# A change to a kernel

A Trainium2 kernel in raw Bass. Each change is traced through the code before it is run; then its result is given, and at the end why.

## The inputs

From the reference program:

~~~python
D_MODEL = 1024
BATCH = 1
SEQ = 1024
DEPTH = 1
DEC_BATCH = 1
DEC_SEQ = 64
PAST_LEN = 2048
CHUNK = 64
D_RNN = 1024
N_RNN_HEADS = 16
RNN_BLOCK = D_RNN // N_RNN_HEADS
CONV_W = 4
LRU_C = 8.0
N_HEADS = 16
HEAD_DIM = 64
D_ATTN = N_HEADS * HEAD_DIM
Q_BLOCK = 128
N_GROUPS = 4
EXPERTS_PER_GROUP = 8
N_EXPERTS = N_GROUPS * EXPERTS_PER_GROUP
TOP_K = 2
D_EXPERT = 512
MOE_BLOCK = 128
EPS = 1e-6
NEG_INF = -1e30
D_IN = 2 * D_RNN + 3 * D_ATTN + N_HEADS + 2 * D_MODEL
SPLIT_POINTS = (D_RNN, 2 * D_RNN, 2 * D_RNN + D_ATTN, 2 * D_RNN + 2 * D_ATTN, 2 * D_RNN + 3 * D_ATTN,
                2 * D_RNN + 3 * D_ATTN + N_HEADS, 2 * D_RNN + 3 * D_ATTN + N_HEADS + D_MODEL)
kernel_name = "hawk_fox_hier_moe_stream_step"
~~~

The reference program's inputs, by name, type and shape:

~~~text
x_prompt: float32 [1, 1024, 1024]
x_sample: float32 [1, 64, 1024]
cache_k: float32 [1, 1, 2048, 16, 64]
cache_v: float32 [1, 1, 2048, 16, 64]
cache_logf: float32 [1, 1, 2048, 16]
state_conv: float32 [1, 1, 3, 1024]
state_rglru: float32 [1, 1, 1024]
norm1_g: float32 [1, 1024]
w_in: float32 [1, 1024, 7184]
conv_w: float32 [1, 4, 1024]
conv_b: float32 [1, 1024]
w_a: float32 [1, 16, 64, 64]
b_a: float32 [1, 1024]
w_x: float32 [1, 16, 64, 64]
b_x: float32 [1, 1024]
lru_lambda: float32 [1, 1024]
b_f: float32 [1, 16]
q_norm_g: float32 [1, 64]
k_norm_g: float32 [1, 64]
w_rnn_out: float32 [1, 1024, 1024]
w_attn_out: float32 [1, 1024, 1024]
w_o: float32 [1, 1024, 1024]
norm2_g: float32 [1, 1024]
w_route_group: float32 [1, 1024, 4]
b_route_group: float32 [1, 4]
w_route_expert: float32 [1, 1024, 32]
b_route_expert: float32 [1, 32]
w_gate_e: float32 [1, 32, 1024, 512]
w_up_e: float32 [1, 32, 1024, 512]
w_down_e: float32 [1, 32, 512, 1024]
~~~

## The kernel

This version passes the check below. Parts that the changes do not touch are left out, as marked.

~~~python
import concourse.bass as bass
from concourse import mybir
from contextlib import ExitStack
F32 = mybir.dt.float32
F32R = mybir.dt.float32r
BF16 = mybir.dt.bfloat16
I32 = mybir.dt.int32
U32 = mybir.dt.uint32
ALU = mybir.AluOpType
ACT = mybir.ActivationFunctionType
X_AXIS = mybir.AxisListType.X
P = 128
D = 1024
KT = D // P
T_PROMPT, T_SAMPLE, PAST = 1024, 64, 2048
# ... lines 16 to 20 left out
BANK = 512
# ... lines 22 to 25 left out
HEADS, HD = 16, 64
# ... lines 27 to 29 left out
GROUPS, PER_GROUP = 4, 8
EXPERTS = GROUPS * PER_GROUP
F_EXP = 512
FT = F_EXP // P
TOP_K = 2
CAP = 96
OVER_MAX = TOP_K * T_ALL // CAP
BLOCKS_MAX = (EXPERTS + OVER_MAX + 1) // 2 * 2
SLOTS = BLOCKS_MAX * CAP
# ... lines 39 to 47 left out
class Chain:
    def __init__(self, eng, sem, base=0):
        self.eng, self.sem, self.base, self.n = eng, sem, base, 0
    def __call__(self, ins, tell=None):
# ... lines 52 to 54 left out
        if tell is not None:
# ... lines 56 to 58 left out
def alone(eng, g):
    eng.sem_inc(g.apart, 1)
# ... lines 61 to 67 left out
def log1p_steps(nc, chain, out, z, s, s2, acc):
    v = nc.vector
    chain(v.tensor_scalar(s, z, 2.0, None, ALU.add))
# ... lines 71 to 73 left out
    chain(v.tensor_scalar(acc, s2, 1.0 / 17.0, 1.0 / 15.0, ALU.mult, ALU.add))
    for k in (13, 11, 9, 7, 5, 3, 1):
        chain(v.tensor_tensor(acc, acc, s2, ALU.mult))
        chain(v.tensor_scalar(acc, acc, 1.0 / k, None, ALU.add))
    chain(v.scalar_tensor_tensor(out, acc, 2.0, s, ALU.mult, ALU.mult))
LOG1P_STEPS = 5 + 14 + 1
def normalize(nc, g):
    with ExitStack() as ctx:
        sb = lambda name, shape, dt=F32: ctx.enter_context(nc.sbuf_tensor(name, shape, dt))
# ... lines 83 to 100 left out
        with nc.Block() as block:
# ... lines 102 to 117 left out
            def _(act):
                def round_tile(t):
                    act.wait_ge(xT_taken, t + 1)
                    nc.scalar.copy(g.xh[:, :, t * P:(t + 1) * P], scaled[:, t % 2, :, :]).then_inc(xh_ready, 1)
# ... lines 122 to 136 left out
            def _(pool):
# ... lines 138 to 144 left out
                chain(nc.gpsimd.affine_select(out=g.before[:, :], in_=g.ones[:, :], compare_op=ALU.is_gt, fill=0.0,
# ... lines 146 to 166 left out
            def _(dve):
# ... lines 168 to 178 left out
                for t in range(NT):
                    dve.wait_ge(sq_ready, t + 1)
                    chain(nc.vector.tensor_scalar(rstd[:, t:t + 1], ss[:, t:t + 1], 1.0 / D, EPS, ALU.mult, ALU.add))
# ... lines 182 to 193 left out
def forget_gates(nc, g):
    with ExitStack() as ctx:
        sb = lambda name, shape, dt=F32: ctx.enter_context(nc.sbuf_tensor(name, shape, dt))
# ... lines 197 to 215 left out
        with nc.Block() as block:
# ... lines 217 to 264 left out
            def _(act):
                act.wait_ge(f_loaded, 48)
                nc.scalar.copy(wf_parts[0][:, :, :], w_f[:, :, :]).then_inc(wf_rounded, 1)
                act.wait_ge(fT_ready, 1)
                nc.scalar.copy(f_T[:, :], new_ps[:, 0:T_PAD]).then_inc(fT_taken, 1)
                for n in range(3):
                    act.wait_ge(g.w_loaded[n], 16)
                    nc.scalar.copy(g.w_parts[0][:, :, n * P:(n + 1) * P], g.w_raw[n % 2][:, :, :]).then_inc(g.w_rounded, 1)
                act.wait_ge(e_asked, 1)
                nc.scalar.activation(e[:, :], e[:, :], ACT.Exp).then_inc(e_ready, 1)
                nc.scalar.copy(c_parts[:, 2, :], ones_row[:, 0:T_PROMPT]).then_inc(c_split, 1)
                act.wait_ge(sums_ready, 1)
                nc.scalar.copy(c_parts[:, 0, :], neg_c_p[:, :]).then_inc(c_split, 1)
                nc.scalar.copy(cs_parts[:, 0, :], neg_c_s[:, :]).then_inc(c_split, 1)
            @block.vector
            def _(dve):
# ... lines 281 to 286 left out
                chain(v.tensor_tensor(z[:, 0:F].rearrange("p (t h) -> p t h", h=HEADS),
                                      f_ps[:, 0:F].rearrange("p (t h) -> p t h", h=HEADS),
                                      b_f[:, :].unsqueeze(1).to_broadcast([P, NT, HEADS]), ALU.add))
# ... lines 290 to 308 left out
def recurrent(nc, g):
    GATE_UNITS = 2 * len(CHUNKS)
    Y_CLEARS = 3
    Y_ROWS = (SLOTS - (EXPERTS - 1) * CAP) // (KT * Y_CLEARS)
    assert Y_ROWS <= P and Y_ROWS * Y_CLEARS * KT == SLOTS - (EXPERTS - 1) * CAP
    with ExitStack() as ctx:
        sb = lambda name, shape, dt=F32: ctx.enter_context(nc.sbuf_tensor(name, shape, dt))
# ... lines 316 to 321 left out
        H = CONV_W - 1
# ... lines 323 to 342 left out
        with nc.Block() as block:
# ... lines 344 to 380 left out
            def _(pool):
                nc.gpsimd.memset(zrows[:, :], 0.0).then_inc(zrows_ready, 1)
                pool.wait_ge(zrows_ready, 1)
                with pool.Fori(0, KT) as c:
                    pool.wait_ge(ux_ready, c + 1)
                    alone(pool, g)
                    for j in range(Y_CLEARS):
                        pool.dma_start(g.slot_y[bass.ds(c * (Y_CLEARS * Y_ROWS) + ((EXPERTS - 1) * CAP + j * Y_ROWS), Y_ROWS), :],
# ... lines 389 to 427 left out
            def _(act):
                def round_x(c):
                    act.wait_ge(x_loaded, c * 16 + 16)
                    nc.scalar.copy(wx_split[0][:, :, :], w_x[:, :, :]).then_inc(x_rounded, 1)
                def round_g(c):
                    act.wait_ge(g_loaded, c * 16 + 16)
                    nc.scalar.copy(wg_split[0][:, :, :], w_g[:, :, :]).then_inc(g_rounded, 1)
                def step(c, more):
# ... lines 436 to 438 left out
                    chain(nc.scalar.copy(conv_in[:, H:H + 2 * THIRD].rearrange("p (j t) -> p j t", t=THIRD), ux_ps[:, 0:2, 0:THIRD]))
                    chain(nc.scalar.copy(conv_in[:, H + 2 * THIRD:H + T_PROMPT], ux_ps[:, 2, 0:T_PROMPT - 2 * THIRD]))
                    chain(nc.scalar.copy(conv_in[:, 2 * H + T_PROMPT:], ux_ps[:, 2, T_PROMPT - 2 * THIRD:T_ALL - 2 * THIRD]))
                    for j in range(H):
                        at = H + T_PROMPT + j
                        chain(nc.scalar.copy(conv_in[:, at:at + 1], vec(V_HIST + j)), conv_ready if j == H - 1 else None)
                    if more:
                        round_x(c + 1)
                    else:
                        act.wait_ge(g.gate_loaded, KT * 16 + 16)
                        nc.scalar.copy(wx_split[0][:, :, :], w_x[:, :, :]).then_inc(g.gate_rounded, 1)
# ... lines 450 to 477 left out
            def _(dve):
# ... lines 479 to 489 left out
                def step(c, more):
# ... lines 491 to 494 left out
                    for dst, n, src in parts:
                        chain(v.tensor_scalar(u_sb[:, dst:dst + n], conv_in[:, src + H:src + H + n], vec(V_CONV + H),
                                              vec(V_CONVB), ALU.mult, ALU.add))
                    for j in range(H):
                        for dst, n, src in parts:
                            chain(v.scalar_tensor_tensor(u_sb[:, dst:dst + n], conv_in[:, src + j:src + j + n],
                                                         vec(V_CONV + j), u_sb[:, dst:dst + n], ALU.mult, ALU.add))
# ... lines 502 to 513 left out
                    chain(v.scalar_tensor_tensor(v_sb[:, :], v_sb[:, :], 1.0, th_sb[:, :], ALU.add, ALU.mult), var_ready)
# ... lines 515 to 518 left out
                    chain(v.tensor_tensor_scan(h_sb[:, 0:T_PROMPT], a_sb[:, 0:T_PROMPT], i_sb[:, 0:T_PROMPT], 0.0,
                                               ALU.mult, ALU.add))
                    chain(v.tensor_tensor_scan(h_sb[:, T_PROMPT:T_ALL], a_sb[:, T_PROMPT:T_ALL], i_sb[:, T_PROMPT:T_ALL],
                                               vec(V_H0), ALU.mult, ALU.add))
                    for n, at in enumerate((T_PROMPT - 1, T_ALL - 1)):
                        chain(v.tensor_copy(tails[:, 2 * H + n, bass.ds(c, 1)], h_sb[:, at:at + 1]))
# ... lines 525 to 537 left out
def project(nc, g, sems, call, branch, w_out, gate_col, add, tag):
    with ExitStack() as ctx:
        sb = lambda name, shape, dt=F32: ctx.enter_context(nc.sbuf_tensor(tag + name, shape, dt))
# ... lines 541 to 549 left out
        before = call * KT
# ... lines 551 to 556 left out
        with nc.Block() as block:
            @block.sync
            def _(sp):
# ... lines 560 to 565 left out
                for k in range(KT):
                    if k == 2 * (1 - call):
                        sp.wait_ge(g_split, before + 1)
                        load_p(0)
                    sp.dma_start(b_raw[:, k, :], branch[k]).then_inc(b_loaded[load_of(k)], 16)
                with sp.Fori(0, KT - 1) as c:
                    sp.wait_ge(p_split, before + c + 1)
                    alone(sp, g)
                    load_g(c + 1)
                    sp.wait_ge(g_split, before + c + 2)
# ... lines 576 to 581 left out
            def _(pe):
# ... lines 583 to 591 left out
                def gate(c):
                    pe.wait_ge(g_split, before + c + 1)
                    pe.wait_ge(sig_ready, before + c + 1)
                    one_product(gate_ps, wg_split, (g.xh, g.xl)).then_inc(gate_ready, 1)
                def proj(c):
                    pe.wait_ge(p_split, before + c + 1)
                    pe.wait_ge(proj_taken, before + c + 1)
                    for k in range(KT):
                        pe.wait_ge(b_split, before + k + 1)
# ... lines 601 to 611 left out
            def _(act):
                def round_g(c):
                    act.wait_ge(g_loaded, (before + c) * 16 + 16)
                    nc.scalar.copy(wg_split[0][:, :, :], w_raw[:, :, :]).then_inc(g_rounded, 1)
                def round_p(c):
                    act.wait_ge(p_loaded, (before + c) * 16 + 16)
                    nc.scalar.copy(wp_split[0][:, :, :], w_raw[:, :, :]).then_inc(p_rounded, 1)
                def step(c, more):
                    act.wait_ge(gate_ready, before + c + 1)
                    act.wait_ge(b_split, before + KT)
                    act.wait_ge(proj_taken, before + c + 1)
                    nc.scalar.activation(thirds(sig[:, :]), gate_ps[:, :, 0:THIRD], ACT.Sigmoid).then_inc(sig_ready, 1)
                    if more:
                        round_g(c + 1)
                        act.wait_ge(proj_ready, before + c + 1)
                        round_p(c + 1)
                    elif call == 0:
                        act.wait_ge(g.x_loaded, 16)
                        nc.scalar.copy(wg_split[0][:, :, :], w_raw[:, :, :]).then_inc(g.x_rounded, 1)
                if call == 0:
                    round_g(0)
                for k in range(KT):
# ... lines 634 to 636 left out
                    nc.scalar.copy(b_parts[0][:, k, :], b_raw[:, k, :]).then_inc(b_rounded, 1)
# ... lines 638 to 641 left out
            def _(dve):
                v = nc.vector
                def rest_g(c):
                    dve.wait_ge(g_rounded, before + c + 1)
                    v.tensor_tensor(wg_split[1][:, :, :], w_raw[:, :, :], wg_split[0][:, :, :], ALU.subtract).then_inc(g_split, 1)
                def rest_p(c):
                    dve.wait_ge(p_rounded, before + c + 1)
                    v.tensor_tensor(wp_split[1][:, :, :], w_raw[:, :, :], wp_split[0][:, :, :], ALU.subtract).then_inc(p_split, 1)
                V_STEPS = 2 if add else 1
                def step(c, more):
# ... lines 652 to 657 left out
                    dve.wait_ge(proj_ready, before + c + 1)
                    dve.wait_ge(sig_ready, before + c + 2)
                    m = g.mT[:, bass.ds(c, 1), 0:T_WIDE].rearrange("p o t -> p (o t)")
                    if add:
                        chain(v.tensor_tensor(thirds(sig[:, :]), thirds(sig[:, :]), proj_ps[:, :, 0:THIRD], ALU.mult))
                        chain(v.tensor_tensor(m, m, sig[:, :], ALU.add), proj_taken)
# ... lines 664 to 670 left out
                for k in range(KT):
                    if k == 2 * (1 - call):
                        rest_p(0)
                    dve.wait_ge(b_rounded, before + k + 1)
# ... lines 675 to 678 left out
def attend(nc, g):
# ... lines 680 to 724 left out
    with ExitStack() as ctx:
        sb = lambda name, shape, dt=F32: ctx.enter_context(nc.sbuf_tensor(name, shape, dt))
# ... lines 727 to 733 left out
        high = sb("qk_high", [P, 2, 2, T_PROMPT], F32R)
        cross = sb("qk_cross", [P, 2, 2, T_PROMPT], F32R)
        q_s, k_s = sb("q_s", [P, P]), sb("k_s", [P, T_SAMPLE])
        which, c_past, c_tail = sb("which", [4, P], F32R), sb("c_past", [4, PAST], F32R), sb("c_tail", [4, T_SAMPLE], F32R)
# ... lines 738 to 769 left out
        high_ready, cross_ready, copy_ready = ([sem(f"{n}_ready{h}") for h in range(2)] for n in ("high", "cross", "copy"))
# ... lines 771 to 778 left out
        with nc.Block() as block:
# ... lines 780 to 837 left out
            def _(pool):
                po = nc.gpsimd
                def load_c(p, h):
                    pool.dma_start(high[HD:HD + 3, h, 1, :], g.c_rows[bass.ds(p * 2 + h, 1)].rearrange("o r t -> (o r) t"))\
                        .then_inc(c_loaded[h], 16)
                def load_c_stream(p):
                    for r in range(2):
                        src = g.c_stream[r, bass.ds(p * 2, 2), :]
                        pool.dma_start(c_past[2 * r:2 * r + 2, :], src[:, 0:PAST]).then_inc(cs_loaded, 16)
                        pool.dma_start(c_tail[2 * r:2 * r + 2, :], src[:, PAST:]).then_inc(cs_loaded, 16)
# ... lines 848 to 860 left out
                def copy_high(p, h, c):
# ... lines 862 to 864 left out
                    po.tensor_copy(cross[0:HD, h, 0, cols], high[0:HD, h, 0, cols]).then_inc(copy_ready[h], 1)
# ... lines 866 to 872 left out
                pool.dma_start(g.which[:, :].rearrange("r c -> (r c)").unsqueeze(0), high[0:1, 1, 1, 0:BANK]).then_inc(which_stored, 16)
# ... lines 874 to 925 left out
            def _(pe):
# ... lines 927 to 945 left out
                def max_chunk(n):
# ... lines 947 to 950 left out
                    last = te.matmul(max_ps[:, 0:w], high[0:HD + 2, h, 0, t * P:(t + 1) * P], high[0:HD + 2, h, 1, c0:c0 + w],
# ... lines 952 to 977 left out
                def step(i, ahead):
# ... lines 979 to 984 left out
                    def score(s):
# ... lines 986 to 1000 left out
                        te.matmul(out[:, 0:q1 - q0], high[0:HD + 3, h, 1, j * P:(j + 1) * P], high[0:HD + 3, h, 0, q0:q1],
# ... lines 1002 to 1140 left out
            def _(act):
                sc = nc.scalar
                def take_tile(p, t, acc, first=False):
                    act.wait_ge(qkv_ready, p * NT + t + 1)
                    alone(act, g)
                    sc.copy(v_next[:, t, :], acc[:, 2 * P:QKV]).then_inc(tile_taken, 1)
                    sc.copy(qk_sb[:, t, :, :], acc[:, 0:2 * P].rearrange("p (n d) -> p n d", n=4)).then_inc(tile_taken, 1)
# ... lines 1148 to 1152 left out
                    sc.activation(squares[:, :, :], qk_sb[:, t, :, :], ACT.Square).then_inc(squared, 1)
                def round_w(p, n):
                    act.wait_ge(w_loaded[n], p * 16 + 16)
                    alone(act, g)
                    sc.copy(w_parts[0][:, :, n * P:(n + 1) * P], w_raw[n % 2][:, :, :]).then_inc(w_rounded, 1)
                def root(p, half):
# ... lines 1159 to 1161 left out
                    sc.activation(rstd[:, t0:t1, :], rstd[:, t0:t1, :], ACT.Sqrt).then_inc(rstd_ready, 1)
                def take_qk(h, b, bank):
                    cols = slice(2 * b * P, (2 * b + 2) * P)
                    by_z = turn_ps[0:HD, bank, :].rearrange("p (n z c) -> p z n c", n=2, z=2)
                    sc.copy(high[0:HD, h, :, cols].rearrange("p z (n c) -> p z n c", n=2), by_z).then_inc(chain_a, 1)
                    sc.copy(cross[HD:P, h, 1, cols].rearrange("p (n c) -> p n c", n=2), by_z[:, 1, :, :]).then_inc(high_ready[h], 1)
                def take_rows(u, bank):
                    h, c = UNITS[u]
                    sc.copy(high[HD:HD + 3, h, 0, c * BANK:(c + 1) * BANK], turn_ps[HD:HD + 3, bank, :]).then_inc(rows_ready, 1)
                act.wait_ge(chain_g, 10)
                sc.copy(high[0:1, 1, 1, 0:BANK], out_T[0:1, 0:BANK]).then_inc(ones_ready, 1)
                for h in range(2):
                    ones = sc.copy(high[HD:HD + 3, h, 0, :].rearrange("p (t c) -> p t c", c=P),
# ... lines 1175 to 1195 left out
                def step(i, ahead, more):
                    use = TURNS if ahead else TURNS_LAST
                    def exp(s):
# ... lines 1199 to 1204 left out
                        sc.activation(probsT[s % 2][:, 0:q1 - q0], st_ps[s % 2][:, 0:q1 - q0], ACT.Exp).then_inc(exp_ready, 1)
# ... lines 1206 to 1210 left out
                    def fill(item):
# ... lines 1212 to 1220 left out
                        elif what == "qs":
                            bank = await_turn(item)
                            for h in range(2):
                                sc.copy(q_s[rows_of(h), rows_of(h)], turn_ps[rows_of(h), bank, 0:HD]).then_inc(chain_a, 1)
                            sc.copy(k_s[:, :], turn_ps[:, bank, P:P + T_SAMPLE]).then_inc(qs_ready, 1)
# ... lines 1226 to 1228 left out
                        elif what == "past":
                            bank = await_turn(item)
                            sc.copy(kT_past[:, n * BANK:(n + 1) * BANK], turn_ps[:, bank, :]).then_inc(turn_taken[bank], 1)
                        elif what == "ss":
# ... lines 1233 to 1236 left out
                            sc.activation(probs_s[n][:, 0:w], turn_ps[:, bank, 0:w], ACT.Exp, bias=neg_max[:, n:n + 1],
# ... lines 1238 to 1241 left out
                        elif what == "root":
                            root(i + 1, n)
                            sc.activation(warm[:, n:n + 1], g.ident[:, 0:1], ACT.Exp).then_inc(chain_a, 1)
                        elif what == "w" and more:
                            round_w(i + 2, n)
                        elif what == "sp":
                            bank = await_turn(item)
                            rows, w = (P, BANK) if n < TAIL else (T_SAMPLE, P)
                            sc.copy(turned_s[n][0:rows, 0:w], turn_ps[0:rows, bank, 0:w]).then_inc(sp_ready, 1)
# ... lines 1251 to 1253 left out
                            if n == TAIL:
                                act.wait_ge(scale_asked, i + 1)
                                alone(act, g)
                                sc.activation(scale[:, :], neg_max[:, 0:NP], ACT.Exp, bias=neg_max[:, NP:NP + 1], scale=-1.0)\
                                    .then_inc(scale_ready, 1)
                    x = 0
                    sc.activation(warm[:, 2:3], g.ident[:, 0:1], ACT.Exp).then_inc(chain_a, 1)
# ... lines 1261 to 1287 left out
            def _(dve):
# ... lines 1289 to 1306 left out
                def mean(chain, p, half):
# ... lines 1308 to 1310 left out
                    chain(v.tensor_scalar(rstd[:, t0:t1, :], rstd[:, t0:t1, :], 1.0 / HD, EPS, ALU.mult, ALU.add))
# ... lines 1312 to 1319 left out
                def take_cross(p, h, b, bank):
# ... lines 1321 to 1325 left out
                    for z in range(2):
                        into = slice(HD, P) if z == 0 else slice(0, HD)
                        v.tensor_tensor(halves(cross[into, h, z, cols]), by_z[:, z, :, :], halves(high[0:HD, h, z, cols]),
                                        ALU.subtract).then_inc(cross_ready[h], 1)
                def maximum(i, n):
                    u, t, c0 = MAXES[n]
                    w = min(BANK, (t + 1) * P - c0)
                    taken = n if i is None else max_count(i, n)
# ... lines 1334 to 1360 left out
                def step(i, ahead):
                    use = TURNS if ahead else TURNS_LAST
                    chain = Chain(dve, chain_v, i * V_STEPS + V_FIRST)
                    def take_out(n):
# ... lines 1365 to 1374 left out
                        into = out_T[mine, c * BANK + n0:c * BANK + n1]
                        chain(v.reciprocal(into, out_ps[u % 2][other, n0:n1]))
                        chain(v.tensor_tensor(into, out_ps[u % 2][mine, n0:n1], into, ALU.mult), out_taken if q == OUTS - 1 else None)
# ... lines 1378 to 1382 left out
                    def fill(item):
# ... lines 1384 to 1413 left out
                        elif what == "sum":
# ... lines 1415 to 1421 left out
                            for c in range(1, NP):
                                chain(v.scalar_tensor_tensor(o_s, o_part[:, c, :], scale[:, c:c + 1], o_s, ALU.mult, ALU.add),
# ... lines 1424 to 1447 left out
class RouteTables:
    def __init__(self, nc, ctx):
        OVER = BLOCKS_MAX - EXPERTS
        sb = lambda name, shape, dt=F32: ctx.enter_context(nc.sbuf_tensor("t_" + name, shape, dt))
        self.bias = sb("bias", [P, GROUPS + EXPERTS])
        self.counting, self.numbers = sb("counting_i", [P, CAP], I32), sb("numbers_i", [P, NT], I32)
# ... lines 1454 to 1456 left out
        self.ones_e = sb("ones_e", [P, EXPERTS])
def merge(nc, g, x1, xn2, logits, tables):
    R = GROUPS + EXPERTS
    with ExitStack() as ctx:
        sb = lambda name, shape, dt=F32: ctx.enter_context(nc.sbuf_tensor("m_" + name, shape, dt))
# ... lines 1462 to 1468 left out
        turned_sb = [raw[:, 0, :].rearrange("p (k t) -> p k t", k=KT) for raw in w_raw]
# ... lines 1470 to 1485 left out
        with nc.Block() as block:
            @block.sync
            def _(sp):
# ... lines 1489 to 1496 left out
                sp.dma_start(tables.bias[:, GROUPS:], row(g.b_route_expert[0]).to_broadcast([P, EXPERTS])).then_inc(r_loaded, 16)
# ... lines 1498 to 1556 left out
            def _(act):
                sc = nc.scalar
                chain = Chain(act, chain_a)
                def take(t):
# ... lines 1561 to 1563 left out
                    chain(sc.copy(turned_sb[t % 2][:, :, :], turn_ps[:, :, :]), turn_taken)
                def round_m(t):
                    if t >= 2:
                        act.wait_ge(prod_ready, t - 1)
                    sc.copy(m_parts[t % 2][0][:, :, 0:rows(t)], g.mT[:, :, t * P:t * P + rows(t)]).then_inc(m_rounded, 1)
                round_m(0)
                for n in range(W_PARTS):
                    act.wait_ge(w_loaded[n % 2], 16 * (n // 2 + 1))
                    sc.copy(w_o[0][:, ks_of(n), :], w_raw[n % 2][:, :, :]).then_inc(w_rounded, 1)
                round_m(1)
                for t in range(NT):
# ... lines 1575 to 1579 left out
                    chain(sc.activation(xn2[:, t, :], x1[:, t, :], ACT.Square, accum_out=ss[:, t:t + 1]), sq_ready)
                    act.wait_ge(mean_ready, t + 1)
                    chain(sc.activation(ss[:, t:t + 1], ss[:, t:t + 1], ACT.Sqrt), rstd_ready)
                    take(t)
            @block.vector
            def _(dve):
# ... lines 1586 to 1600 left out
                chain(v.tensor_scalar(tables.down4[:, :], tables.ramp[:, 0:GROUPS], -1.0, float(GROUPS), ALU.mult, ALU.add))
                chain(v.tensor_scalar(tables.down8[:, :], tables.ramp[:, 0:PER_GROUP], -1.0, float(PER_GROUP), ALU.mult, ALU.add))
                chain(v.tensor_scalar(tables.steps[:, :], tables.ramp[:, 1:BLOCKS_MAX - EXPERTS + 1], float(CAP), None, ALU.mult))
                for t in range(NT):
                    dve.wait_ge(prod_ready, t + 1)
                    n = rows(t)
                    chain(v.tensor_tensor(x1[0:n, t, :], x1[0:n, t, :], prod[0:n, t % 2, :], ALU.add), x1_ready)
# ... lines 1608 to 1610 left out
                    chain(v.tensor_scalar(ss[:, t:t + 1], ss[:, t:t + 1], 1.0 / D, EPS, ALU.mult, ALU.add))
# ... lines 1612 to 1617 left out
                chain(v.tensor_tensor(logits[:, :, :], logits[:, :, :], tables.bias[:, :].unsqueeze(1).to_broadcast([P, NT, R]), ALU.add))
def route(nc, g, w, s, tables, logits, gates, slots, passes, expert_of, tokens):
    OVER = BLOCKS_MAX - EXPERTS
    WIDE = tokens.shape[1]
    with ExitStack() as ctx:
        sb = lambda name, shape, dt=F32: ctx.enter_context(nc.sbuf_tensor("q_" + name, shape, dt))
        ramp, number, steps, ones_e = tables.ramp, tables.number, tables.steps, tables.ones_e
        down4, down8 = tables.down4, tables.down8
        resume, after_or_at = sb("resume", [P, EXPERTS, NT]), sb("after_or_at", [P, P])
# ... lines 1627 to 1634 left out
        both, run = sb("both", [P, EXPERTS, NT]), sb("run", [P, EXPERTS, NT])
        weighed = sb("weighed", [P, NT, EXPERTS])
        over, over_end, over_start = sb("over", [P, EXPERTS]), sb("over_end", [P, EXPERTS]), sb("over_start", [P, EXPERTS])
        compared = sb("compared", [P, EXPERTS, OVER])
        rank, expert, start, times, block_of, slot_f = (sb(n, [P, TOP_K, NT]) for n in
                                                        ("rank", "expert", "start", "times", "block_of", "slot_f"))
        ge = sb("ge", [P, TOP_K * NT, OVER])
        pass_cmp, pass_sum = sb("pass_cmp", [1, OVER // 2]), sb("pass_sum", [1, 1])
        table_f = sb("table_f", [1, BLOCKS_MAX])
# ... lines 1644 to 1649 left out
        W = NT * EXPERTS
        with nc.Block() as block:
            @block.sync
            def _(sp):
                for c in range(PIECES):
                    w.load(sp, g, c, 0)
# ... lines 1656 to 1664 left out
            def _(act):
# ... lines 1666 to 1669 left out
                for c in range(RING):
                    act.wait_ge(w.loaded[c], 16)
                    nc.scalar.copy(s.w_hi[c][:, :], w.raw[c][:, :]).then_inc(s.wh_ready, 1)
            @block.tensor
            def _(pe):
# ... lines 1675 to 1678 left out
                nc.tensor.matmul(counts_ps[:, 1, 0:EXPERTS], g.ones[:, :], run[:, :, NT - 1], start=True, stop=True).then_inc(counts_ready, 1)
# ... lines 1680 to 1685 left out
            def _(dve):
                v, chain = nc.vector, Chain(dve, chain_v)
                tt, ts = v.tensor_tensor, v.tensor_scalar
                wide = lambda ap: ap.unsqueeze(1).to_broadcast([P, NT, EXPERTS])
# ... lines 1690 to 1694 left out
                chain(tt(after_or_at[:, :], g.before[:, :], g.ones[:, :], ALU.subtract))
# ... lines 1696 to 1704 left out
                chain(v.scalar_tensor_tensor(wide8[:, :, :], pick[0][:, :, :], NEG, inner[:, :, :], ALU.mult, ALU.add))
# ... lines 1706 to 1712 left out
                chain(tt(both[:, :, :].rearrange("p e t -> p t e"), flat[0], flat[1], ALU.add))
# ... lines 1714 to 1716 left out
                chain(v.tensor_tensor_scan(whole(run[:, :, :]), whole(resume[:, :, :]), whole(both[:, :, :]), 0.0,
                                           ALU.mult, ALU.add), both_ready)
                chain(tt(s3[:, :], s3[:, :], s1[:, :], ALU.subtract), exp_asked)
                for n in range(TOP_K):
                    chain(tt(weighed[:, :, :], flat[n], wide(ramp[:, 0:EXPERTS]), ALU.mult))
                    chain(v.reduce_sum(expert[:, n, :], weighed[:, :, :], axis=X_AXIS))
                dve.wait_ge(counts_ready, 1)
                ranks = counts_ps[:, 0, 0:W].rearrange("p (e t) -> p t e", t=NT)
                chain(tt(compared[:, :, :], counts_ps[:, 1, 0:EXPERTS].unsqueeze(2).to_broadcast([P, EXPERTS, OVER]),
                         steps[:, :].unsqueeze(1).to_broadcast([P, EXPERTS, OVER]), ALU.is_gt))
                chain(v.reduce_sum(over[:, :], compared[:, :, :], axis=X_AXIS))
                chain(v.tensor_tensor_scan(over_end[:, :], ones_e[:, :], over[:, :], 0.0, ALU.mult, ALU.add))
# ... lines 1729 to 1737 left out
                chain(v.scalar_tensor_tensor(two(rank), two(times), -float(CAP), two(rank), ALU.mult, ALU.add))
                chain(tt(two(block_of), two(start), two(times), ALU.add))
                chain(tt(two(block_of), two(block_of), two(expert), ALU.subtract))
                chain(ts(two(block_of), two(block_of), float(EXPERTS - 1), None, ALU.add))
                chain(ts(two(slot_f), two(times), 1.0, None, ALU.min))
                chain(tt(two(block_of), two(block_of), two(slot_f), ALU.mult))
                chain(tt(two(block_of), two(block_of), two(expert), ALU.add))
                both_of = number_of[:, :, :, :].rearrange("p s t b -> p (s t) b")
                chain(tt(row_of[:, :, :], two(rank).unsqueeze(2).to_broadcast([P, TOP_K * NT, CAP]),
                         ramp[:, :].unsqueeze(1).to_broadcast([P, TOP_K * NT, CAP]), ALU.is_equal))
                chain(tt(both_of, two(block_of).unsqueeze(2).to_broadcast([P, TOP_K * NT, WIDE]),
                         ramp[:, 0:WIDE].unsqueeze(1).to_broadcast([P, TOP_K * NT, WIDE]), ALU.is_equal))
                for n in range(TOP_K):
                    chain(tt(number_of[:, n, :, :], number_of[:, n, :, :].bitcast(F32),
                             number[:, :].unsqueeze(2).to_broadcast([P, NT, WIDE]), ALU.mult),
                          rows_ready if n == TOP_K - 1 else None)
                chain(v.scalar_tensor_tensor(two(slot_f), two(block_of), float(CAP), two(rank), ALU.mult, ALU.add))
                chain(v.tensor_copy(slots[:, :, :], slot_f[:, :, :]))
                dve.wait_ge(exp_ready, 2)
                chain(v.reduce_sum(s4[:, :], wide4[:, :, :], axis=X_AXIS))
                chain(v.reciprocal(s4[:, :], s4[:, :]))
                chain(ts(s1[:, :], s3[:, :], 1.0, None, ALU.add))
                chain(v.reciprocal(s1[:, :], s1[:, :]))
                dve.wait_ge(tokens_ready, 1)
                chain(v.tensor_copy(s.token[:, :], tokens_ps[:, 0:1]), first_ready)
                chain(v.tensor_copy(tokens[:, :], tokens_ps[:, :]))
# ... lines 1764 to 1770 stand in the diff
                         ramp[0:1, 0:OVER].unsqueeze(2).to_broadcast([1, OVER, EXPERTS]), ALU.is_le))
                chain(v.reduce_sum(table_f[:, EXPERTS:], by_block, axis=X_AXIS))
                chain(ts(table_f[:, :], table_f[:, :], float(EXPERTS - 1), None, ALU.min))
                chain(v.tensor_copy(expert_of[:, :], table_f[:, :]))
                chain(tt(gates[:, 0, :], s1[:, :], s4[:, :], ALU.mult))
                chain(tt(gates[:, 1, :], gates[:, 0, :], s3[:, :], ALU.mult))
                for c in range(RING):
                    dve.wait_ge(s.wh_ready, c + 1)
                    tt(s.w_lo[c][:, :], w.raw[c][:, :], s.w_hi[c][:, :], ALU.subtract).then_inc(s.wl_ready, 1)
PIECES, PIECE, RING = 6, 2048, 3
class ExpertWeights:
# ... lines 1782 to 1795 stand in the diff
        self.xb, self.token = sb("x", [CAP, D]), sb("token", [CAP, 1], U32)
        self.w_hi, self.w_lo = ([sb(f"w_{part}{u}", [P, PIECE], F32R) for u in range(RING)] for part in ("hi", "lo"))
        self.x_loaded, self.wh_ready, self.wl_ready = g.sem("e_x_loaded"), g.sem("e_wh_ready"), g.sem("e_wl_ready")
def experts(nc, g, w, s, passes, expert_of, tokens, x1, gates, slots):
    with ExitStack() as ctx:
        sb = lambda name, shape, dt=F32: ctx.enter_context(nc.sbuf_tensor("e_" + name, shape, dt))
        xb, token, w_hi, w_lo = s.xb, s.token, s.w_hi, s.w_lo
        x_hi, x_lo = sb("xT_hi", [P, KT, CAP], F32R), sb("xT_lo", [P, KT, CAP], F32R)
        act_sb, h_sb = sb("act", [CAP, F_EXP]), sb("h", [CAP, F_EXP])
        h_hi, h_lo = sb("hT_hi", [P, FT, CAP], F32R), sb("hT_lo", [P, FT, CAP], F32R)
        y_sb = sb("y", [CAP, D])
        got = [sb(f"got{t}", [P, D]) for t in range(NT)]
        late, early, g_1 = (sb(name, [P, NT]) for name in ("late", "early", "g_1"))
        s_f, g_f = sb("s_f", [P, TOP_K, NT]), sb("g_f", [P, TOP_K, NT])
        order = sb("order", [P, TOP_K, NT], U32)
        rows = lambda t: T_SAMPLE if t == PT else P
        xT_ps = ctx.enter_context(nc.psum_tensor("e_xT_ps", [P, 2, BANK], F32))
        hT_ps = ctx.enter_context(nc.psum_tensor("e_hT_ps", [P, BANK], F32))
        gate_ps = ctx.enter_context(nc.psum_tensor("e_gate_ps", [CAP, F_EXP], F32))
        up_ps = ctx.enter_context(nc.psum_tensor("e_up_ps", [CAP, F_EXP], F32))
        y_ps = ctx.enter_context(nc.psum_tensor("e_y_ps", [CAP, D], F32))
        sem = lambda name: g.sem("e_" + name)
        x_turned, xh_ready, xl_ready = sem("x_turned"), sem("xh_ready"), sem("xl_ready")
        x_loaded, wh_ready, wl_ready, w_used = s.x_loaded, s.wh_ready, s.wl_ready, sem("w_used")
        act_ready, h_ready, h_turned = sem("act_ready"), sem("h_ready"), sem("h_turned")
        hh_ready, hl_ready, y_kept, y_stored = sem("hh_ready"), sem("hl_ready"), sem("y_kept"), sem("y_stored")
        gathered = [sem(f"gathered{t}") for t in range(NT)]
        ordered, chain_s, summed, out_stored = sem("ordered"), sem("chain_s"), sem("summed"), sem("out_stored")
        limits = dict(min_val=EXPERTS // 2, max_val=BLOCKS_MAX // 2)
        x_view = lambda t: t[:, :, :].rearrange("p (a k) c -> p a (k c)", a=2)
        h_view = lambda t: t[:, :, :].rearrange("p f c -> p (f c)")
        with nc.Block() as block:
            @block.sync
            def _(sp):
                def load_in(e, split):
                    for c in range(4):
                        sp.wait_ge(wh_ready, split + c + 1)
                        sp.wait_ge(wl_ready, split + c + 1)
                        alone(sp, g)
                        w.load(sp, g, c, e)
                def load_down(e, ready):
                    for c in range(4, PIECES):
                        sp.wait_ge(wh_ready, ready[c - 4])
                        sp.wait_ge(wl_ready, ready[c - 4])
                        alone(sp, g)
                        w.load(sp, g, c, e)
                expert = lambda at: sp.value_load(expert_of[0:1, bass.ds(at, 1)], min_val=0, max_val=EXPERTS - 1)
                n = sp.value_load(passes[0:1, 0:1], **limits)
                load_in(expert(1), 0)
# ... lines 1845 to 1851 stand in the diff
                    sp.dma_start(out, x1[0:rows(t), t, :]).then_inc(out_stored, 16)
                sp.wait_ge(out_stored, 16 * NT)
            @block.gpsimd
            def _(pool):
                def gather_x(b, taken):
                    nc.gpsimd.tensor_copy(token[:, :], tokens[:, bass.ds(b, 1)]).then_inc(g.taken, 1)
                    pool.wait_ge(g.taken, taken)
                    alone(pool, g)
                    pool.indirect_dma_start(out=xb[:, :], out_offset=None, in_=g.normed[:, :],
                                            in_offset=bass.IndirectOffsetOnAxis(ap=token[:, 0:1], axis=0)).then_inc(x_loaded, 16)
                n = pool.value_load(passes[0:1, 0:1], **limits)
                with pool.Fori(0, n * 2) as i:
                    pool.wait_ge(x_turned, i + 1)
                    alone(pool, g)
                    gather_x(i + 1, i + (g.taken_was + 1))
                pool.wait_ge(x_loaded, n * 32 + 16)
                alone(pool, g)
                def collect(pick, t):
                    pool.indirect_dma_start(out=got[t][0:rows(t), :], out_offset=None, in_=g.slot_y[:, :],
                                            in_offset=bass.IndirectOffsetOnAxis(ap=order[0:rows(t), pick, t:t + 1], axis=0))\
                        .then_inc(gathered[t], 16)
                pool.wait_ge(ordered, 1)
                pool.wait_ge(y_stored, n * 32 + 16)
                alone(pool, g)
# ... lines 1876 to 1883 left out
            def _(pe):
# ... lines 1885 to 1898 left out
                def piece(c, u, at):
                    pe.wait_ge(wh_ready, at + 1)
                    pe.wait_ge(wl_ready, at + 1)
                    alone(pe, g)
                    for r in range(4):
# ... lines 1904 to 1910 left out
                        last = product(nc, out, parts, (w_hi[u][:, cols], w_lo[u][:, cols]), k == 0, k == last_k)
                    last.then_inc(w_used, 1)
                def inner(b, later):
# ... lines 1914 to 1919 left out
                    piece(0, 0, b * PIECES)
                    if later:
                        turn_h(b - 1)
                    piece(1, 1, b * PIECES + 1)
                    piece(2, 2, b * PIECES + 2)
                    piece(3, 0, b * PIECES + 3)
                def outer(b, u, at):
                    pe.wait_ge(hh_ready, b + 1)
                    pe.wait_ge(hl_ready, b + 1)
                    alone(pe, g)
                    pe.wait_ge(y_kept, b + 1)
                    alone(pe, g)
                    piece(4, u, at)
                    piece(5, u + 1, at + 1)
                n = pe.value_load(passes[0:1, 0:1], **limits)
                pe.sem_inc(y_kept, 1)
                pe.sem_inc(w_used, RING)
                turn_x(0)
                inner(0, False)
                turn_x(1)
                pe.wait_ge(w_used, RING + 4)
                pe.sem_inc(w_used, 2)
                with pe.Fori(0, n * 2 - 1) as i:
                    inner(i + 1, True)
                    turn_x(i + 2)
                    outer(i, 1, i * PIECES + PIECES + 4)
                turn_h(n * 2 - 1)
                outer(n * 2 - 1, 0, n * (2 * PIECES))
# ... lines 1948 to 1958 stand in the diff
                def high_h(b):
                    act.wait_ge(h_turned, b + 1)
                    sc.copy(h_view(h_hi), hT_ps[:, 0:FT * CAP]).then_inc(hh_ready, 1)
                def silu(b):
                    act.wait_ge(w_used, b * PIECES + RING + 2)
                    sc.activation(act_sb[:, :], gate_ps[:, :], ACT.Silu).then_inc(act_ready, 1)
                def keep_y(b, used):
                    act.wait_ge(w_used, used + RING)
                    act.wait_ge(y_stored, b * 16 + 32)
                    alone(act, g)
                    sc.copy(y_sb[:, :], y_ps[:, :]).then_inc(y_kept, 1)
                def store_y(b):
                    act.wait_ge(y_kept, b + 2)
                    alone(act, g)
                    act.dma_start(g.slot_y[bass.ds(b * CAP, CAP), :], y_sb[:, :]).then_inc(y_stored, 16)
                def step(b, later):
                    at = b * PIECES
                    high(0, 0, b, at)
                    high(1, 1, b, at + 1)
                    high(2, 2, b, at + 2)
                    if later:
                        keep_y(b - 2, at)
                    high_h(b - 1)
                    high(3, 0, b, at + 3)
                    silu(b)
                    if later:
                        store_y(b - 2)
                    high(4, 1, b - 1, at + 4)
                    high(5, 2, b - 1, at + 5)
                    high_x(b + 1)
                n = act.value_load(passes[0:1, 0:1], **limits)
                act.sem_inc(y_stored, 32)
                high_x(0)
                high(3, 0, 0, 3)
                silu(0)
                high_x(1)
                act.wait_ge(wh_ready, 4)
                act.sem_inc(wh_ready, 2)
# ... lines 1997 to 2006 stand in the diff
                act.wait_ge(y_stored, n * 32 + 32)
                alone(act, g)
            @block.vector
            def _(dve):
                v = nc.vector
                def low(c, u, at):
                    dve.wait_ge(wh_ready, at + 1)
                    dve.wait_ge(w_used, at + 1)
                    alone(dve, g)
                    v.tensor_tensor(w_lo[u][:, :], w.raw[c][:, :], w_hi[u][:, :], ALU.subtract).then_inc(wl_ready, 1)
                def low_x(b):
                    dve.wait_ge(xh_ready, b + 1)
                    v.tensor_tensor(x_view(x_lo), xT_ps[:, :, 0:4 * CAP], x_view(x_hi), ALU.subtract).then_inc(xl_ready, 1)
                def low_h(b):
                    dve.wait_ge(hh_ready, b + 1)
                    v.tensor_tensor(h_view(h_lo), hT_ps[:, 0:FT * CAP], h_view(h_hi), ALU.subtract).then_inc(hl_ready, 1)
                def hidden(b):
                    dve.wait_ge(act_ready, b + 1)
                    dve.wait_ge(w_used, b * PIECES + RING + 4)
                    alone(dve, g)
                    v.tensor_tensor(h_sb[:, :], act_sb[:, :], up_ps[:, :], ALU.mult).then_inc(h_ready, 1)
                n = dve.value_load(passes[0:1, 0:1], **limits)
                chain = Chain(dve, chain_s)
                low_x(0)
                low(3, 0, 3)
                hidden(0)
                low_x(1)
                dve.wait_ge(wl_ready, 4)
                dve.sem_inc(wl_ready, 2)
                with dve.Fori(0, n * 2 - 1) as i:
                    at = i * PIECES + PIECES
                    low(0, 0, at)
                    low(1, 1, at + 1)
                    low(2, 2, at + 2)
                    low_h(i)
                    low(3, 0, at + 3)
                    low(4, 1, at + 4)
# ... lines 2044 to 2051 stand in the diff
                for pick, swapped, kept in ((0, late, early), (1, early, late)):
                    chain(v.tensor_tensor(order[:, pick, :], s_f[:, 0, :], s_f[:, 1, :], ALU.max if pick else ALU.min),
                          ordered if pick else None)
                    chain(v.tensor_tensor(g_f[:, pick, :], gates[:, 0, :], kept[:, :], ALU.mult))
                    chain(v.tensor_tensor(g_1[:, :], gates[:, 1, :], swapped[:, :], ALU.mult))
                    chain(v.tensor_tensor(g_f[:, pick, :], g_f[:, pick, :], g_1[:, :], ALU.add))
                low_h(n * 2 - 1)
                for pick in range(TOP_K):
                    for t in range(NT):
                        dve.wait_ge(gathered[t], 16 * pick + 16)
                        if pick:
                            dve.wait_ge(summed, t + 1)
                        v.scalar_tensor_tensor(x1[0:rows(t), t, :], got[t][0:rows(t), :], g_f[0:rows(t), pick, t:t + 1],
                                               x1[0:rows(t), t, :], ALU.mult, ALU.add).then_inc(summed, 1)
def back(nc, g, mixed):
    with ExitStack() as ctx:
# ... lines 2068 to 2074 stand in the diff
            with nc.sbuf_tensor("xn2", [P, NT, D], F32) as xn2:
                merge(nc, g, x1, xn2, logits, tables)
            mixed.close()
            with ExitStack() as weights:
                w = ExpertWeights(nc, g, weights)
                s = ExpertParts(nc, g, weights)
                route(nc, g, w, s, tables, logits, gates, slots, passes, expert_of, tokens)
                experts(nc, g, w, s, passes, expert_of, tokens, x1, gates, slots)
_INS = ["x_prompt", "x_sample", "cache_k", "cache_v", "cache_logf", "state_conv", "state_rglru", "norm1_g", "w_in",
        "conv_w", "conv_b", "w_a", "b_a", "w_x", "b_x", "lru_lambda", "b_f", "q_norm_g", "k_norm_g", "w_rnn_out",
        "w_attn_out", "w_o", "norm2_g", "w_route_group", "b_route_group", "w_route_expert", "b_route_expert",
        "w_gate_e", "w_up_e", "w_down_e"]
_OUTS = [("out_y_p", (1, T_PROMPT, D)), ("out_y_s", (1, T_SAMPLE, D)),
         ("out_k_p", (1, 1, T_PROMPT, HEADS, HD)), ("out_v_p", (1, 1, T_PROMPT, HEADS, HD)),
         ("out_lf_p", (1, 1, T_PROMPT, HEADS)), ("out_conv_p", (1, 1, CONV_W - 1, D)), ("out_h_p", (1, 1, D)),
         ("out_k_s", (1, 1, T_SAMPLE, HEADS, HD)), ("out_v_s", (1, 1, T_SAMPLE, HEADS, HD)),
         ("out_lf_s", (1, 1, T_SAMPLE, HEADS)), ("out_conv_s", (1, 1, CONV_W - 1, D)), ("out_h_s", (1, 1, D))]
class Shared:
    pass
def layer(nc, ctx, a):
    g = Shared()
    (g.x_prompt, g.x_sample, g.cache_k, g.cache_v, g.cache_logf, g.state_conv, g.state_rglru, g.norm1_g, g.w_in,
     g.conv_w, g.conv_b, g.w_a, g.b_a, g.w_x, g.b_x, g.lru_lambda, g.b_f, g.q_norm_g, g.k_norm_g, g.w_rnn_out,
     g.w_attn_out, g.w_o, g.norm2_g, g.w_route_group, g.b_route_group, g.w_route_expert, g.b_route_expert,
# ... lines 2099 to 2101 left out
    sb = lambda name, shape, dt=F32: ctx.enter_context(nc.sbuf_tensor(name, shape, dt))
# ... lines 2103 to 2119 left out
    g.c_stream = nc.dram_tensor("c_stream", [2, HEADS, KV_SAMPLE], F32R, kind="Internal").ap()
    g.which = nc.dram_tensor("which_rows", [4, P], F32R, kind="Internal").ap()
    g.ident, g.ones, g.before = sb("ident", [P, P]), sb("ones", [P, P]), sb("before", [P, P])
# ... lines 2123 to 2155 left out
    with g.right:
        back(nc, g, mixed)
# ... lines 2158 to 2172 left out
~~~

## The check

Each version is built for the chip and then run in the instruction-level simulator with its race detector on. The run must end, and the outputs must be finite and agree with the reference within bounds. A version can fail by a data race, a semaphore race, a deadlock, NaN or inf, wrong values, a read of memory that it has not written, or a refusal by the build. The simulator fills memory that was never written with NaN and refuses most reads of bytes that still belong to an earlier tile.

## Change 1, to the kernel above

~~~diff
--- before.py
+++ after.py
@@ -1764,7 +1764,8 @@
                 chain(ts(pass_cmp[:, :], ramp[0:1, 0:OVER // 2], 2.0, None, ALU.mult))
                 chain(tt(pass_cmp[:, :], over_end[0:1, EXPERTS - 1:EXPERTS].to_broadcast([1, OVER // 2]), pass_cmp[:, :], ALU.is_gt))
                 chain(v.reduce_sum(pass_sum[:, :], pass_cmp[:, :], axis=X_AXIS))
-                chain(ts(passes[:, :], pass_sum[:, :], float(EXPERTS // 2), None, ALU.add))
+                for back in range(2):
+                    chain(ts(passes[:, back:back + 1], pass_sum[:, :], float(EXPERTS // 2 - back), None, ALU.add))
                 chain(v.tensor_copy(table_f[:, 0:EXPERTS], ramp[0:1, 0:EXPERTS]))
                 by_block = compared[0:1, :, :].rearrange("p e o -> p (e o)").rearrange("p (o e) -> p o e", e=EXPERTS)
                 chain(tt(by_block, over_end[0:1, :].unsqueeze(1).to_broadcast([1, OVER, EXPERTS]),
@@ -1782,14 +1783,14 @@
     def __init__(self, nc, g, ctx):
         self.raw = [ctx.enter_context(nc.sbuf_tensor(f"e_raw{c}", [P, PIECE], F32)) for c in range(PIECES)]
         self.loaded = [g.sem(f"e_loaded{c}") for c in range(PIECES)]
-    def load(self, sp, g, c, e):
+    def load(self, sp, g, c, e, into=None):
         half = slice(c % 2 * 2, c % 2 * 2 + 2)
         if c < 4:
             w = (g.w_gate_e, g.w_up_e)[c // 2]
             src = w[0, bass.ds(e, 1)].rearrange("o (a p b) n -> p (o a) (b n)", p=P, b=2)[:, half, :]
         else:
             src = g.w_down_e[0, bass.ds(e, 1)].rearrange("o (a p) n -> p (o a) n", p=P)[:, half, :]
-        sp.dma_start(self.raw[c][:, :].rearrange("p (a n) -> p a n", a=2), src).then_inc(self.loaded[c], 16)
+        sp.dma_start(self.raw[c if into is None else into][:, :].rearrange("p (a n) -> p a n", a=2), src).then_inc(self.loaded[c], 16)
 class ExpertParts:
     def __init__(self, nc, g, ctx):
         sb = lambda name, shape, dt=F32: ctx.enter_context(nc.sbuf_tensor("e_" + name, shape, dt))
@@ -1845,7 +1846,13 @@
                 with sp.Fori(0, n * 2 - 2) as i:
                     load_in(expert(i + 2), i * PIECES + PIECES)
                     load_down(expert(i + 1), (i * PIECES + PIECES + 5, i * PIECES + PIECES + 6))
-                load_down(expert(n * 2 - 1), (n * (2 * PIECES), n * (2 * PIECES)))
+                last = expert(n * 2 - 1)
+                before = sp.value_load(passes[0:1, 1:2], min_val=EXPERTS // 2 - 1, max_val=BLOCKS_MAX // 2 - 1)
+                for u in range(2):
+                    sp.wait_ge(wh_ready, before * (2 * PIECES) + (PIECES + 1 + u))
+                    sp.wait_ge(wl_ready, before * (2 * PIECES) + (PIECES + 1 + u))
+                    alone(sp, g)
+                    w.load(sp, g, 4 + u, last, u)
                 for t in range(NT):
                     sp.wait_ge(summed, NT + t + 1)
                     out = g.out_y_s[0] if t == PT else g.out_y_p[0, t * P:(t + 1) * P, :]
@@ -1948,11 +1955,11 @@
             @block.scalar
             def _(act):
                 sc = nc.scalar
-                def high(c, u, b, at):
+                def high(c, u, b, at, raw=None):
                     act.wait_ge(w.loaded[c], b * 16 + 16)
                     act.wait_ge(w_used, at + 1)
                     alone(act, g)
-                    sc.copy(w_hi[u][:, :], w.raw[c][:, :]).then_inc(wh_ready, 1)
+                    sc.copy(w_hi[u][:, :], w.raw[c if raw is None else raw][:, :]).then_inc(wh_ready, 1)
                 def high_x(b):
                     act.wait_ge(x_turned, b + 1)
                     sc.copy(x_view(x_hi), xT_ps[:, :, 0:4 * CAP]).then_inc(xh_ready, 1)
@@ -1997,10 +2004,10 @@
                 step(1, False)
                 with act.Fori(0, n * 2 - 2) as i:
                     step(i + 2, True)
-                high(4, 0, n * 2 - 1, n * (2 * PIECES))
-                high(5, 1, n * 2 - 1, n * (2 * PIECES) + 1)
+                high(4, 0, n * 2 - 1, n * (2 * PIECES), raw=0)
+                high(5, 1, n * 2 - 1, n * (2 * PIECES) + 1, raw=1)
+                high_h(n * 2 - 1)
                 keep_y(n * 2 - 2, n * (2 * PIECES))
-                high_h(n * 2 - 1)
                 store_y(n * 2 - 2)
                 keep_y(n * 2 - 1, n * (2 * PIECES) + 2)
                 store_y(n * 2 - 1)
@@ -2044,8 +2051,8 @@
                     low(5, 2, at + 5)
                     hidden(i + 1)
                     low_x(i + 2)
-                low(4, 0, n * (2 * PIECES))
-                low(5, 1, n * (2 * PIECES) + 1)
+                low(0, 0, n * (2 * PIECES))
+                low(1, 1, n * (2 * PIECES) + 1)
                 chain(v.tensor_copy(s_f[:, :, :], slots[:, :, :]))
                 chain(v.tensor_tensor(late[:, :], s_f[:, 0, :], s_f[:, 1, :], ALU.is_gt))
                 chain(v.tensor_scalar(early[:, :], late[:, :], -1.0, 1.0, ALU.mult, ALU.add))
@@ -2068,7 +2075,7 @@
         sb = lambda name, shape, dt=F32: ctx.enter_context(nc.sbuf_tensor(name, shape, dt))
         x1 = sb("x1", [P, NT, D])
         gates, slots = sb("gates", [P, TOP_K, NT]), sb("slots", [P, TOP_K, NT], U32)
-        passes, expert_of = sb("passes", [1, 1], I32), sb("expert_of", [1, BLOCKS_MAX], I32)
+        passes, expert_of = sb("passes", [1, 2], I32), sb("expert_of", [1, BLOCKS_MAX], I32)
         tokens = sb("tokens", [CAP, BLOCKS_MAX + 2], U32)
         with nc.sbuf_tensor("logits", [P, NT, GROUPS + EXPERTS], F32) as logits, ExitStack() as kept:
             tables = RouteTables(nc, kept)
~~~

### Trace

1. The hunks, in order.
- Route writes `passes[:, 0:1]` and `passes[:, 1:2]` in place of `passes[:, :]`.
- `ExpertWeights.load` gains `into`, which changes the raw buffer but leaves `self.loaded[c]` as the semaphore.
- SP's last down load now reads `passes[0:1, 1:2]` as `before`, waits at `before * 12 + 7 + u`, and loads pieces 4 and 5 into raw[0] and raw[1].
- ACT's `high` gains `raw`.
- ACT's tail reads raw[0] and raw[1], and `high_h(n * 2 - 1)` moves ahead of `keep_y(n * 2 - 2, ...)`.
- DVE's tail calls `low(0, 0, 12n)` and `low(1, 1, 12n+1)`.
- `passes` becomes [1, 2] I32.

2. Are the new bytes of `passes` written before they are read? Two chained `ts` instructions write columns 0 and 1 with `pass_sum + 16` and `pass_sum + 15` (EXPERTS // 2 = 16). All readers of `passes[0:1, 0:1]` still get n. SP's new `value_load` of column 1 gets n-1, within `EXPERTS // 2 - 1` and its upper limit. The read is in the experts block, after the route block that wrote it. The local name `back` shadows the function only inside `route`. The growth is 4 bytes per partition. An fp32 result into an I32 output is what column 0 had. This closes.

3. Numbering of wh_ready. Route makes 3 increments, `high(3, 0, 0, 3)` makes the fourth, and `act.sem_inc(wh_ready, 2)` brings it to 6. `step(1, False)` then does pieces 0,1,2,3 of block 1 (indices 6..9) and 4,5 of block 0 (indices 10, 11). In general step b covers indices 6b..6b+5. The last, b = 2n-1, covers 12n-6..12n-1, and the tail covers 12n and 12n+1. DVE's `low` calls follow the same order for wl_ready.

4. Is raw[0] free when the new load overwrites it? The load's wait for u=0 is (n-1)*12 + 7 = 12n-5, on both wh_ready and wl_ready. That means index 12n-6, piece 0 of block 2n-1, has been copied by ACT and subtracted by DVE. For u=1 the value is 12n-4, index 12n-7+2 = 12n-5, piece 1. With n=16 these are 187 and 188, indices 186 and 187; step 31 begins at 186. The last `load_in`, at i = 2n-3, loaded expert 2n-1 into raw[0..3], so no later load_in touches them. PE reads only w_hi and w_lo. The raw bytes are safe to overwrite.

5. Do the tail readers get the right bytes? `high(4, 0, 2n-1, 12n, raw=0)` waits for `loaded[4]` at (2n-1)*16 + 16 = 32n, the total of 2n loads of 16, so it holds only after every load on that semaphore has landed. `low(0, 0, 12n)` waits wh_ready 12n+1 and subtracts w_hi[0] from raw[0]. Piece 5 runs alike with raw[1] and w_hi[1]. Data and indices agree with `outer(n * 2 - 1, 0, n * (2 * PIECES))`.

6. Does the moved `high_h` overwrite h_hi while PE's `outer(2n-2)` still reads it? It waits `h_turned` at 2n, raised by `turn_h(n * 2 - 1)`, which stands after the Fori whose last trip holds `outer(2n-2)`. The Trainium skill's TensorE page says matmuls start and complete in program order, so that increment follows those reads. Could the move deadlock? `turn_h(2n-1)` precedes `outer(2n-1)`, the one that needs y_kept = 2n, supplied by `keep_y(2n-2)`. `outer(2n-2)` needs y_kept 2n-1, which step 2n-1's `keep_y(2n-3)` already supplies. No cycle appears. The body of `turn_h` is left out, but the order of the calls shows no wait on the later keep.

7. Step 5 covered only the last wait on `loaded[4]`; what of the wait before it? ACT's last loop trip, b = 2n-1, runs `high(4, 1, b - 1, at + 4)`, which waits `loaded[4]` at (2n-2)*16 + 16 = 32n-16. With n=16 that is 496, meant to be met by the load of block 30's down piece into raw[4].

8. When is that load issued and when does the next increment source start? SP's last loop trip, i = 2n-3 = 29, runs `load_down(expert(30), (29*6+11, 29*6+12))`, that is, after wh_ready and wl_ready reach 185 for piece 4 and 186 for piece 5. SP then waits for 187 and issues `w.load(sp, g, 4, last, 0)`, which also does `.then_inc(self.loaded[4], 16)`.

9. Does 187 imply that block 30's raw[4] load has landed? Value 187 comes from `high(0, 0, 31, 186)`, which waits `loaded[0]` and `w_used`. The first ACT instruction to wait for the raw[4] load is `high(4, 1, 30, 190)`, raising wh_ready to 191, four copies later. Value 187 on wl_ready depends on the same `high(0)` copy and on `w_used`, not on `loaded[4]`. So no wait on SP's path covers it.

10. How did the old line cover it? It waited for `n * (2 * PIECES)` = 192 on both, which follows the copies at indices 190 and 191, hence follows ACT's waits on `loaded[4]` and `loaded[5]` at 496. The changed count removes that ordering along with the buffer dependence.

11. Could the two DMAs' order on one queue stand in for it? The DMA page of the Trainium skill says completion is not FIFO per issuing engine, and that two in-flight DMAs sharing one semaphore let a wait pass on a mix of increments from the two. From 480 on `loaded[4]`, the wait for 496 can then count part of the raw[0] load's 16 while part of raw[4] is still stale. `loaded[5]` stands alike: block 30's load at 186, the new one at 188, and the wait for 496 at index 191.

12. Weighing: the buffers, tail counts, register and moved `high_h` hold. The unheld point is that the last two loads of each of `loaded[4]` and `loaded[5]` can be in flight together while ACT waits for the earlier one's value. The missing ordering exists for every n and does not hang on data, and it is met before the tail. The forecast is a semaphore race; stale weights would be its consequence.

Verdict before the run: it fails with a semaphore race (chance of passing: 12 in 100).

### Result

The version failed with a semaphore race.

~~~text
SemaphoreRace: Activation (I-8910) waits for semaphore $131 e_loaded4 >= 496, which can be met by SP (I-8294) (incremented it to 496) and also by SP (I-8348) (incremented it to 512): on hardware the wait may pass after either.
~~~

## Trying a fix

Steps 8 to 11 found this: Activation (I-8910) waits for 496 on e_loaded4; SP's I-8294 is block 30's load, I-8348 the new raw[0] load. Repair: count redirected loads on loaded[0] and loaded[1], whose 512 is awaited first; this also mends e_loaded5.

~~~diff
--- before.py
+++ after.py
@@ -1791,5 +1791,6 @@
         else:
             src = g.w_down_e[0, bass.ds(e, 1)].rearrange("o (a p) n -> p (o a) n", p=P)[:, half, :]
-        sp.dma_start(self.raw[c if into is None else into][:, :].rearrange("p (a n) -> p a n", a=2), src).then_inc(self.loaded[c], 16)
+        at = c if into is None else into
+        sp.dma_start(self.raw[at][:, :].rearrange("p (a n) -> p a n", a=2), src).then_inc(self.loaded[at], 16)
 class ExpertParts:
     def __init__(self, nc, g, ctx):
@@ -1957,5 +1958,5 @@
                 sc = nc.scalar
                 def high(c, u, b, at, raw=None):
-                    act.wait_ge(w.loaded[c], b * 16 + 16)
+                    act.wait_ge(w.loaded[c if raw is None else raw], b * 16 + 16)
                     act.wait_ge(w_used, at + 1)
                     alone(act, g)
@@ -2005,6 +2006,6 @@
                 with act.Fori(0, n * 2 - 2) as i:
                     step(i + 2, True)
-                high(4, 0, n * 2 - 1, n * (2 * PIECES), raw=0)
-                high(5, 1, n * 2 - 1, n * (2 * PIECES) + 1, raw=1)
+                high(4, 0, n * 2, n * (2 * PIECES), raw=0)
+                high(5, 1, n * 2, n * (2 * PIECES) + 1, raw=1)
                 high_h(n * 2 - 1)
                 keep_y(n * 2 - 2, n * (2 * PIECES))
~~~

The new load of raw[0] follows wh_ready 187, hence ACT's wait for 512 on e_loaded0; its increment to 528 comes after that wait. ACT's tail waits for 2n * 16 + 16 = 528. raw[1] runs alike at 188. e_loaded4 and e_loaded5 now end at 496. The remaining risk is the moved high_h, first reached now, which rests on PE's order; it appears sound. Chance of passing: 88 in 100.

The patched version passed the check.

The run confirms that the patch cures the race and that the moved `high_h` passes with it; it was not run on a chip. No order is added and nothing of the change is given up: the last down loads still go early into raw[0] and raw[1]. The same edits serve both pieces, and the two pieces were not tested apart.

## Why change 1 failed

The rule is the race detector's: where a wait counts DMA increments, an increment that it does not count must be ordered after that wait, or after the increments that it counts. Before the change, SP's wait for 192 put the last loads behind ACT's waits at indices 190 and 191. The DMA page of the Trainium skill gives the chip's side: two DMAs in flight on one semaphore can meet a wait before the earlier has landed, so stale weights could be read (not run).

The trace in hindsight. The forecast was right. Steps 7 to 9 decided it, step 10 found what had protected the old line, and step 11 gave the chip's mechanism and the second pair on `loaded[5]`. The formulas 32n-16 and 32n give the message's values with n = 16. Step 6 rested partly on the left-out body of `turn_h`; the moved `high_h` stays in the patched version, so the check accepts it there.

To carry over. When a DMA load is moved earlier, check whether an earlier load on its completion semaphore is still awaited. If that wait does not count the new increment, the increment must be ordered after that wait or after the increments that the wait counts; the release of the buffer alone does not give this unless it follows that wait or those increments. Where neither order holds, the load can count on a semaphore for which one does, as in the patch.
